# Layer with sigmoid-product attention, gated convolution branch, projections and LayerNorms

A Trainium2 kernel in Tile, and a series of changes to it. Each change is traced through the code, then its result is given.

The kernel processes the sequence in two halves of two 512-column chunks, and splits the fp32 operands of its projections into high and low F32R parts so that three matmuls form one product. Projection, normalization and output work is cut into pieces on a `Fill` list, where every `add` counts the delayed entries down by one. Convolution steps come from `slow` after pieces of cost above 1, and the loop over the items that `weave_attention` orders calls `emit_fill` between them. PE is under `manual_schedule` and follows the order of the code, while the other engines take ready work. Intermediates such as `asb`, `acv`, `pdr` and `mdr` go through DRAM tiles, and the SBUF and PSUM tiles rotate through tagged slots: seven for `st`, one each for `mu`, `sum`, `cu`, `cy` and `ys`. Tile orders a read after the writes that precede it in the code, so the place of each piece on the list decides what it reads.

## The inputs

The reference program's inputs, by name, type and shape:

~~~text
x: float32 [1, 2048, 1024]
ln_in_g: float32 [1024]
ln_in_b: float32 [1024]
w_in: float32 [1, 1024, 9216]
w_sb_proj: float32 [1, 1024, 1024]
conv_w: float32 [1, 31, 1024]
conv_b: float32 [1, 1024]
conv_ln_g: float32 [1, 1024]
conv_ln_b: float32 [1, 1024]
w_cv_proj: float32 [1, 1024, 1024]
w_out: float32 [1, 1024, 1024]
ln_post_g: float32 [1, 1024]
ln_post_b: float32 [1, 1024]
~~~

## The kernel

This version passes the check below.

~~~python
from contextlib import ExitStack
import concourse.bass as bass
import concourse.tile as tile
from concourse import mybir
from concourse.masks import make_identity
from concourse._compat import with_exitstack
F32 = mybir.dt.float32
F32R = mybir.dt.float32r
AF = mybir.ActivationFunctionType
ALU = mybir.AluOpType
P = 128
S = 2048
D = 1024
KB = D // P
CH = 512
NCH = S // CH
HALF = 1024
NPAIR = 8
KW = 31
EPS = 1e-5
ALPHA = 2.0 ** 0.25
QS = 0.125
LOW = 10_000_000
NBW = 4
LEAD = 5.0
LAG = 3
I0 = 1
PACE = 0.8
NQ = 3
W1 = 6
W0 = 3
N1 = 2
O0 = 20
O1 = 5
B0 = 62
N0 = 12
R0 = 17
R1 = 3
QW = 256
COL_Q, COL_K, COL_V, COL_Z, COL_CV, COL_CG, COL_ZC, COL_GS, COL_GC = [i * D for i in range(9)]
@with_exitstack
def layer_kernel(ctx: ExitStack, tc, x, w_in, w_sb, w_cv, w_out, vecs, cw, rows, out):
    nc = tc.nc
    PS = bass.MemoryType.PSUM
    ctx.enter_context(tc.manual_schedule(engines={mybir.EngineType.PE}))
    const = ctx.enter_context(tc.tile_pool(name="const", bufs=1))
    ident = const.tile([P, P], F32, name="ident")
    make_identity(nc, ident)
    ones = const.tile([P, P], F32, name="ones")
    nc.gpsimd.memset(ones, 1.0 / D)
    vec = const.tile([P, 5, KB], F32, name="vec")
    nc.sync.dma_start(out=vec, in_=vecs)
    g_in, b_in, c_b, c_g, c_lb = (vec[:, i, :] for i in range(5))
    cwt = const.tile([P, KB, KW], F32, name="cwt")
    nc.sync.dma_start(out=cwt, in_=cw)
    csum = const.tile([P, KB, (KW + 1) // 2], F32, name="csum")
    nc.vector.tensor_copy(out=csum, in_=cwt[:, :, KW - 1::-2])
    nc.vector.tensor_tensor(out=csum[:, :, :KW // 2], in0=csum[:, :, :KW // 2], in1=cwt[:, :, KW - 2::-2], op=ALU.add)
    mhalf = const.tile([P, 1], F32, name="mhalf")
    nc.gpsimd.memset(mhalf, -0.5)
    mrs = const.tile([P, S // P, 2], F32, name="mrs")
    def dram(shape, dt, name):
        return tc.dram_tile(shape, dt, name=name)
    def dma(dst, src):
        nc.sync.dma_start(out=dst.bitcast(F32) if dst.dtype == F32R else dst,
                          in_=src.bitcast(F32) if src.dtype == F32R else src)
    CM = [(c, m) for c in range(NCH) for m in range(KB)]
    asb = {(c, m): dram([P, CH], F32, f"asb{c}_{m}") for c, m in CM}
    acv = {(c, m): dram([P, CH], F32, f"acv{c}_{m}") for c, m in CM}
    mdr = {(c, m): dram([P, CH], F32, f"mdr{c}_{m}") for c, m in CM}
    pdr = {(c, m): dram([P, CH], F32, f"pdr{c}_{m}") for c, m in CM}
    qdr = {(c, m): dram([2, P, CH], F32R, f"qdr{c}_{m}") for c, m in CM}
    kdr = {(c, m): dram([2, P, CH], F32R, f"kdr{c}_{m}") for c, m in CM}
    vdr = {(c, m, a): dram([P, 4, P], F32R, f"vdr{c}_{m}_{a}") for c, m in CM for a in (0, 1)}
    gat = {(c, m, e): dram([P, CH], F32, f"gat{c}_{m}{e}") for c, m in CM for e in ("s", "c", "z", "b", "u")}
    mud = {c: dram([P, CH], F32, f"mud{c}") for c in range(NCH)}
    xdr = {(c, e): dram([P, KB, CH], F32R, f"xdr{c}_{e}") for c in (2, 3) for e in (0, 1)}
    ydr = {(h, m): dram([P, 2, HALF // 2], F32, f"ydr{h}_{m}") for h in (0, 1) for m in range(KB)}
    ydq = {(h, m): dram([P, 2, HALF // 2], F32, f"ydq{h}_{m}") for h in (0, 1) for m in range(KB)}
    def split(src, hi, lo):
        nc.scalar.activation(hi, src, AF.Copy)
        nc.vector.tensor_tensor(out=lo, in0=src, in1=hi.bitcast(F32), op=ALU.subtract)
    def rsqrt_eps(dst, var, n):
        nc.gpsimd.tensor_scalar(out=dst, in0=var, scalar1=EPS, scalar2=None, op0=ALU.add)
        nc.gpsimd.tensor_tensor(out=dst, in0=dst, in1=mhalf.to_broadcast([P, n]), op=ALU.pow)
    xa = ctx.enter_context(tc.tile_pool(name="xa", bufs=2))
    wp = ctx.enter_context(tc.tile_pool(name="wp", bufs=2))
    sg_p = ctx.enter_context(tc.tile_pool(name="sg", bufs=2))
    cv_p = ctx.enter_context(tc.tile_pool(name="cv", bufs=1))
    sm = ctx.enter_context(tc.tile_pool(name="sm", bufs=4))
    mm_p = ctx.enter_context(tc.tile_pool(name="mmp", bufs=2, space=PS))
    tp_p = ctx.enter_context(tc.tile_pool(name="tpp", bufs=2, space=PS))
    def st(dt=F32):
        return sg_p.tile([P, CH], dt, name="st", tag="st", bufs=7)
    def tpt():
        return tp_p.tile([P, CH], F32, name="tp")
    def load_w(src, col):
        hi = wp.tile([P, KB, P], F32R, name="whi", bufs=2)
        lo = wp.tile([P, KB, P], F32R, name="wlo", bufs=2)
        for g in range(2):
            ks = slice(g * 4, g * 4 + 4)
            raw = wp.tile([P, 4, P], F32, name="wraw", bufs=2)
            nc.sync.dma_start(out=raw, in_=src[col // P][:, ks])
            split(raw, hi[:, ks], lo[:, ks])
        return hi, lo
    class Fill:
        def __init__(self):
            self.pieces = []
            self.blocks = []
            self.later = []
        def add(self, cost, fn):
            self.pieces.append((cost, fn))
            for e in self.later:
                e[0] -= 1
            due = [e[1] for e in self.later if e[0] <= 0]
            self.later = [e for e in self.later if e[0] > 0]
            self.pieces += due
        def delay(self, n, cost, fn):
            self.later.append([n, (cost, fn)])
        def weights(self, n):
            if n < len(self.blocks) and "w" not in self.blocks[n]:
                self.blocks[n]["w"] = load_w(*self.blocks[n]["src"])
        def parts(self, src, col, xs, use, *by):
            b = {"src": (src, col)}
            me = len(self.blocks)
            self.blocks.append(b)
            def chunk(c, acts):
                box = {}
                def piece(g):
                    if g == 0:
                        self.weights(me)
                        box["ps"] = mm_p.tile([P, CH], F32, name="mm")
                        box["by"] = [load(c) for load in by]
                    wh, wl = b["w"]
                    xh, xl = acts()
                    for kb in (2 * g, 2 * g + 1):
                        for n, (l, r) in enumerate(((wh, xh), (wh, xl), (wl, xh))):
                            nc.tensor.matmul(box["ps"], lhsT=l[:, kb], rhs=r[kb], start=(kb == 0 and n == 0),
                                             stop=(kb == KB - 1 and n == 2))
                    if g == 3:
                        with tc.high_priority(offset=500):
                            use(c, box["ps"], *box["by"])
                return [(1.3, lambda g=g: piece(g)) for g in range(4)]
            return [chunk(c, acts) for c, acts in xs], (0, lambda: self.weights(me + 1))
        def extend(self, pieces):
            for p_ in pieces:
                self.add(*p_)
        def soon(self, items, first=1, every=1):
            for k, p_ in enumerate(items):
                self.delay(first + every * k, *p_)
        def block(self, src, col, xs, use, *by, after=None):
            chunks, nxt = self.parts(src, col, xs, use, *by)
            for n, ((c, _), p_) in enumerate(zip(xs, chunks)):
                for g, piece in enumerate(p_):
                    self.add(*piece)
                    if n == 0 and g == 1:
                        self.add(*nxt)
                if after:
                    after(self, c)
        def pair(self, one, two, first=(), freed=((), ())):
            (a, na), (b, nb) = self.parts(*one), self.parts(*two)
            first = list(first)
            if first:
                self.extend(first[:4])
                for g in range(4):
                    self.extend([a[0][g], b[0][g]] + first[4 + 2 * g:6 + 2 * g])
                    if g == 0:
                        self.add(*na)
                for g in range(4):
                    self.extend([a[1][g]] + first[12 + 2 * g:14 + 2 * g])
            else:
                self.extend(a[0][:2] + [na] + a[0][2:])
                self.extend(b[0][:1])
                self.soon(freed[0])
                self.extend(b[0][1:])
                self.extend(a[1])
            self.extend(b[1][:1] + [nb])
            self.soon(freed[1])
            self.extend(b[1][1:])
    xt = {}
    def half(h):
        return (2 * h + 1, 2 * h)
    def xs(h):
        return [(c, lambda c=c: xt[c]) for c in half(h)]
    def prep(c):
        rows_ = []
        def load(j):
            rb = c * 4 + j
            bs = sm.tile([P, 2, 6], F32, name="bs")
            xr = [kv.tile([P, CH], F32, name="xr", tag="k2" if j < 2 else "v2", bufs=8) for _ in range(2)]
            for q in range(2):
                nc.sync.dma_start(out=xr[q], in_=x[rb * P:(rb + 1) * P, q * CH:(q + 1) * CH])
                nc.vector.bn_stats(out=bs[:, q], in_=xr[q])
            nc.vector.bn_aggr(out=mrs[:, rb], in_=bs)
            rsqrt_eps(mrs[:, rb, 1:2], mrs[:, rb, 1:2], 1)
            for q in range(2):
                nc.vector.tensor_scalar(out=xr[q], in0=xr[q], scalar1=mrs[:, rb, 0:1], scalar2=mrs[:, rb, 1:2],
                                        op0=ALU.subtract, op1=ALU.mult)
            rows_.append(xr)
        def turn(kb):
            xh, xl = xa_tile(xt, c)
            tp = tpt()
            for j in range(4):
                nc.tensor.transpose(out=tp[:, j * P:(j + 1) * P],
                                    in_=rows_[j][kb // 4][:, kb % 4 * P:(kb % 4 + 1) * P], identity=ident)
            f = st()
            nc.scalar.activation(f, tp, AF.Identity, scale=g_in[:, kb:kb + 1], bias=b_in[:, kb:kb + 1])
            split(f, xh, xl)
            if c >= 2:
                dma(xdr[c, 0][:, kb], xh)
                dma(xdr[c, 1][:, kb], xl)
        return [(0, lambda j=j: load(j)) for j in range(4)], [(0.44, lambda kb=kb: turn(kb)) for kb in range(KB)]
    def xa_tile(to, key):
        t = [xa.tile([P, CH], F32R, name=n, bufs=2 * KB) for n in ("xh", "xl")]
        hi, lo = to.setdefault(key, ([], []))
        hi.append(t[0])
        lo.append(t[1])
        return t
    def reprep(c):
        def load(kb):
            if kb == 0:
                xt.pop(c)
            for e, t in enumerate(xa_tile(xt, c)):
                dma(t, xdr[c, e][:, kb])
        return [(0, lambda kb=kb: load(kb)) for kb in range(KB)]
    def use_qk(dr, i):
        def use(c, ps):
            hi, lo = st(F32R), st(F32R)
            split(ps, hi, lo)
            dma(dr[c, i][0], hi)
            dma(dr[c, i][1], lo)
        return use
    def block_v(F, i, h):
        vs = {}
        def use(c, ps):
            vs[c] = st()
            nc.scalar.activation(vs[c], ps, AF.Copy)
        def turn(c):
            tp = tpt()
            for j in range(4):
                nc.tensor.transpose(out=tp[:, j * P:(j + 1) * P], in_=vs[c][:, j * P:(j + 1) * P], identity=ident)
            for a in range(2):
                t = st(F32R)
                tv = t.rearrange("p (b e d) -> p b e d", b=4, e=2)
                split(tp.rearrange("p (b e d) -> p b e d", b=4, e=2)[:, :, a], tv[:, :, a], tv[:, :, 1 - a])
                dma(vdr[c, i, a], tv.rearrange("p b e d -> p b (e d)"))
        F.block(w_in, COL_V + i * P, xs(h), use, after=lambda F, c: F.delay(3, 0.44, lambda: turn(c)))
    def silu_to(i, e):
        def use(c, ps):
            s = st()
            nc.scalar.activation(s, ps, AF.Sigmoid)
            nc.vector.tensor_tensor(out=s, in0=ps, in1=s, op=ALU.mult)
            dma(gat[c, i, e], s)
        return use
    def sig_to(i, e):
        def use(c, ps):
            s = st()
            nc.scalar.activation(s, ps, AF.Sigmoid)
            dma(gat[c, i, e], s)
        return use
    def even_odd(t):
        return t.rearrange("p (e n) -> p n e", e=2)
    def block_u(F, m, h):
        sg = {}
        def use_g(c, ps):
            sg[c] = sg_p.tile([P, CH], F32, name="gt", bufs=2)
            nc.scalar.activation(sg[c], ps, AF.Sigmoid)
        def use_v(c, ps):
            u = st()
            nc.vector.tensor_tensor(out=even_odd(u), in0=ps, in1=sg[c], op=ALU.mult)
            dma(gat[c, m, "u"], u)
            if c == 2 * h:
                slow.extend(conv(m, h))
        F.block(w_in, COL_CG + m * P, xs(h), use_g)
        F.block(w_in, COL_CV + m * P, xs(h), use_v)
    H0, H1 = (KW + 1) // 2, KW // 2
    ysum = {}
    HN = HALF // 2
    def conv(m, h):
        n = HN + H1
        def load():
            u = cv_p.tile([P, 2, HN + H0], F32, name="cu")
            for q in range(2):
                dma(u[:, :, q * 256:(q + 1) * 256], gat[2 * h + q, m, "u"].rearrange("p (e n) -> p e n", e=2))
            if h == 1:
                nc.gpsimd.memset(u[:, :, HN:HN + H1], 0.0)
            else:
                dma(u[:, :, HN:HN + H1], gat[2, m, "u"].rearrange("p (e n) -> p e n", e=2)[:, :, :H1])
            return u
        def run():
            u = load()
            for _ in range(4):
                yield
            d0 = cv_p.tile([P, n], F32, name="cd")
            y = cv_p.tile([P, 2, HN], F32, name="cy")
            u0, u1, y0, y1 = u[:, 0], u[:, 1], y[:, 0], y[:, 1]
            nc.vector.tensor_scalar(out=y1, in0=u1[:, :HN], scalar1=csum[:, m, 0:1], scalar2=c_b[:, m:m + 1],
                                    op0=ALU.mult, op1=ALU.add)
            yield
            def tap(dst, src, j, t, first):
                nc.vector.scalar_tensor_tensor(out=dst, in0=src[:, j:j + HN], scalar=t, in1=first, op0=ALU.mult, op1=ALU.add)
            for j in range(1, H0):
                tap(y1, u1, j, csum[:, m, j:j + 1], y1)
                yield
            nc.vector.tensor_tensor(out=d0, in0=u0[:, :n], in1=u1[:, :n], op=ALU.subtract)
            yield
            nc.vector.tensor_tensor(out=u1[:, :n - 1], in0=u0[:, 1:n], in1=u1[:, :n - 1], op=ALU.subtract)
            yield
            for j in range(H0):
                tap(y0, d0, j, cwt[:, m, KW - 1 - 2 * j:KW - 2 * j], y0 if j else y1)
                yield
            for j in range(H1):
                tap(y1, u1, j, cwt[:, m, KW - 2 - 2 * j:KW - 1 - 2 * j], y1)
                yield
            dma(ydr[h, m], y)
            if m == 0:
                ysum[h] = cv_p.tile([P, 2, HN], F32, name="ys")
                nc.vector.tensor_copy(out=ysum[h], in_=y)
            else:
                nc.vector.tensor_tensor(out=ysum[h], in0=ysum[h], in1=y, op=ALU.add)
        return [run()]
    def conv_mean(h):
        def mean(c):
            ps, mu = tpt(), st()
            nc.tensor.matmul(ps, lhsT=ones, rhs=ysum[h][:, :, c % 2 * 256:c % 2 * 256 + 256], start=True, stop=True)
            nc.scalar.activation(mu, ps, AF.Copy)
            dma(mud[c], mu)
        return [lambda c=c: mean(c) for c in half(h)]
    def conv_ln(c):
        nb = CH // P
        box = {}
        hs = slice(c % 2 * 256, c % 2 * 256 + 256)
        h = c // 2
        def copied(ps):
            dst = sg_p.tile([P, CH], F32, name="mu", bufs=1)
            nc.scalar.activation(dst, ps, AF.Copy)
            return dst
        def s2(m):
            y = st()
            dma(y.rearrange("p (e n) -> p e n", e=2), ydr[h, m][:, :, hs])
            nc.vector.tensor_tensor(out=y, in0=y, in1=box["mu"], op=ALU.subtract)
            dma(ydq[h, m][:, :, hs], y.rearrange("p (e n) -> p e n", e=2))
            nc.scalar.activation(y, y, AF.Square)
            if m == 0:
                box["sq"] = sg_p.tile([P, CH], F32, name="sum", bufs=1)
                nc.vector.tensor_copy(out=box["sq"], in_=y)
            else:
                nc.vector.tensor_tensor(out=box["sq"], in0=box["sq"], in1=y, op=ALU.add)
        def m1():
            box["mu"] = sg_p.tile([P, CH], F32, name="mu", bufs=1)
            dma(box["mu"], mud[c])
        def m2():
            ps = tpt()
            for b in range(nb):
                nc.tensor.matmul(ps[:, b:b + 1], lhsT=box["sq"][:, b * P:(b + 1) * P], rhs=ones[:, 0:1], start=True, stop=True)
            v = sm.tile([P, nb], F32, name="var", bufs=2)
            nc.vector.tensor_copy(out=v, in_=ps[:, :nb])
            rsqrt_eps(v, v, nb)
            box["v"] = v
        def m3():
            ps = tpt()
            rb = st()
            nc.vector.tensor_copy(out=rb.rearrange("p (b r) -> p b r", b=nb), in_=box["v"].unsqueeze(2).to_broadcast([P, nb, P]))
            for b in range(nb):
                nc.tensor.matmul(ps[:, b * P:(b + 1) * P], lhsT=rb[:, b * P:(b + 1) * P], rhs=ident, start=True, stop=True)
            box["rs"] = copied(ps)
        def s3(m):
            y, s, z = st(), st(), st()
            dma(y.rearrange("p (e n) -> p e n", e=2), ydq[h, m][:, :, hs])
            dma(z, gat[c, m, "z"])
            nc.vector.tensor_tensor(out=y, in0=y, in1=box["rs"], op=ALU.mult)
            nc.scalar.activation(s, y, AF.Sigmoid, scale=c_g[:, m:m + 1], bias=c_lb[:, m:m + 1])
            nc.scalar.activation(y, y, AF.Identity, scale=c_g[:, m:m + 1], bias=c_lb[:, m:m + 1])
            nc.vector.tensor_tensor(out=y, in0=y, in1=s, op=ALU.mult)
            nc.vector.tensor_tensor(out=z, in0=even_odd(y), in1=z, op=ALU.mult)
            dma(acv[c, m], z)
        wait = [lambda: None] * (W1 if h else W0)
        return ([m1] + wait + [(lambda m=m: s2(m)) for m in range(KB)] + wait + [m2] + wait + [m3]
                + [(lambda m=m: s3(m)) for m in range(KB)])
    def attention(at, kv, lg_p, pv_p):
        dd = at.tile([P, HALF + 1], F32, name="dd", bufs=1)
        nc.gpsimd.memset(dd, 0.0)
        nc.vector.tensor_copy(out=dd[:, 1:129], in_=ident)
        zero = at.tile([P, 1], F32, name="zero", bufs=1)
        nc.gpsimd.memset(zero, 0.0)
        def head(i, a, h):
            k2, v2, qd, ql = {}, {}, {}, {}
            chunks = half(h)
            def load():
                for c in chunks:
                    qs = slice(a * 64, a * 64 + 64)
                    qd[c] = kv.tile([P, CH], F32R, name="qd", bufs=4)
                    for e in range(2):
                        dma(qd[c][e * 64:e * 64 + 64], qdr[c, i][0][qs])
                    ql[c] = kv.tile([64, CH], F32R, name="ql", bufs=4)
                    dma(ql[c], qdr[c, i][1][qs])
                for c in ([1, 0, 2, 3] if h == 0 else [3, 2]):
                    k2[c] = kv.tile([P, CH], F32R, name="k2", bufs=8)
                    for e in range(2):
                        dma(k2[c][e * 64:e * 64 + 64], kdr[c, i][e][qs])
                    v2[c] = kv.tile([P, 4, P], F32R, name="v2", bufs=8)
                    dma(v2[c], vdr[c, i, a])
            po = {}
            steps = []
            for qc in (2 * chunks[0] + 1, 2 * chunks[0], 2 * chunks[1] + 1, 2 * chunks[1]):
                r0 = qc * QW
                pieces = [(r0, HALF), (HALF, S)] if h == 0 else [(r0, S)]
                prev = {}
                for pi, (lo, hi) in enumerate(pieces):
                    steps.append(make_step(i, a, qc, lo, hi, pi == 0, pi == len(pieces) - 1, k2, v2, qd, ql, po, prev,
                                           load if not steps else None))
            return steps
        def make_step(i, a, qc, lo, hi, diag, last, k2, v2, qd, ql, po, prev, load):
            c, q = qc // 2, qc % 2
            hs = slice(a * 64, a * 64 + 64)
            ls = slice(64 - a * 64, 128 - a * 64)
            tiles = {}
            items_l = []
            for j in range(2):
                s0 = lo + (j * P if diag else 0)
                segs = []
                s = s0
                while s < hi:
                    e = min(hi, (s // CH + 1) * CH)
                    segs.append((s, e))
                    s = e
                for n, (s, e) in enumerate(segs):
                    def fn(j=j, s0=s0, s=s, e=e, first=(n == 0), end=(n == len(segs) - 1)):
                        if load and first and j == 0:
                            load()
                        if first:
                            nb = at.tile([P, HALF + 1], F32, name="nb", bufs=NBW)
                            be = at.tile([P, HALF], F32, name="be", bufs=2)
                            tiles[j] = nb, be
                            if diag:
                                nc.gpsimd.memset(nb[:, 0:1], 0.0)
                            else:
                                nc.gpsimd.tensor_copy(out=nb[:, 0:1], in_=prev[j])
                        nb, be = tiles[j]
                        w = e - s
                        kc, ko = s // CH, s % CH
                        js = slice(q * QW + j * P, q * QW + (j + 1) * P)
                        lg = lg_p.tile([P, CH], F32, name="lg")
                        nc.tensor.matmul(lg[:, :w], lhsT=qd[c][:, js], rhs=k2[kc][:, ko:ko + w], start=True, stop=False)
                        nc.tensor.matmul(lg[:, :w], lhsT=ql[c][:, js], rhs=k2[kc][0:64, ko:ko + w], start=False, stop=True)
                        o = s - s0
                        nc.scalar.activation(nb[:, 1 + o:1 + o + w], lg[:, :w], AF.Sigmoid, scale=-QS)
                        nc.scalar.activation(be[:, o:o + w], lg[:, :w], AF.Sigmoid, scale=QS)
                        if end:
                            w = hi - s0
                            n = w if last else w + 1
                            nc.vector.tensor_tensor_scan(
                                out=nb[:, :n], data0=nb[:, :n], data1=dd[:, :n] if diag else zero.to_broadcast([P, n]),
                                initial=1.0, op0=ALU.mult, op1=ALU.add)
                            if not last:
                                prev[j] = nb[:, w:w + 1]
                            nc.vector.tensor_tensor(out=nb[:, :w], in0=nb[:, :w], in1=be[:, :w], op=ALU.mult)
                    items_l.append((0.43 * (e - s) / CH, fn))
            items_t = []
            nt = (hi - lo) // 256
            for t in range(nt):
                box = {}
                def turn(t=t, box=box):
                    tp = tpt()
                    at_ = 0
                    box["mm"] = []
                    for sb in (1, 0):
                        off = t * 256 + sb * P
                        o0 = at_
                        for j in range(2):
                            if diag and j * P > off:
                                continue
                            so = off - (j * P if diag else 0)
                            nc.tensor.transpose(out=tp[:, at_:at_ + P], in_=tiles[j][0][:, so:so + P], identity=ident)
                            at_ += P
                        box["mm"].append((lo + off, o0, at_ - o0))
                    th = at.tile([P, CH], F32R, name="th", bufs=2)
                    tl = at.tile([P, CH], F32R, name="tl", bufs=2)
                    with tc.high_priority(offset=500):
                        split(tp[:, :at_], th[:, :at_], tl[:, :at_])
                    box["t"] = th, tl
                def pv(t=t, box=box):
                    if c not in po:
                        po[c] = pv_p.tile([P, CH], F32, name="pv")
                    o = po[c][:, q * QW:(q + 1) * QW]
                    for n, (s, o0, w) in enumerate(box["mm"]):
                        lv = v2[s // CH][:, (s % CH) // P]
                        for e, tt in enumerate(box["t"]):
                            nc.tensor.matmul(o[:, :w], lhsT=lv, rhs=tt[:, o0:o0 + w],
                                             start=(diag and t == 0 and n == 0 and e == 0),
                                             stop=(last and t == nt - 1 and n == 1 and e == 1))
                    if last and t == nt - 1 and q == 0:
                        with tc.high_priority(offset=500):
                            done(i, a, c, po.pop(c), hs, ls)
                items_t.append(((0.33 if diag and t == 0 else 0.44, turn), (0.33 if diag and t == 0 else 0.44, pv)))
            return items_l, items_t
        def done(i, a, c, ps, hs, ls):
            s, g, z = st(), st(), st()
            nc.scalar.activation(s[hs], ps[ls], AF.Copy)
            dma(z[hs], gat[c, i, "b"][hs])
            nc.vector.tensor_tensor(out=g[hs], in0=ps[hs], in1=s[hs], op=ALU.add)
            nc.vector.tensor_tensor(out=g[hs], in0=g[hs], in1=z[hs], op=ALU.mult)
            dma(asb[c, i][hs], g[hs])
        return head
    def weave_attention(steps):
        ls = []
        pos = 0
        for n, (li, ti) in enumerate(steps):
            for k, it in enumerate(li):
                ls.append((pos + k * len(ti) / len(li) - LEAD, n, it))
            pos += len(ti)
        outl, np_ = [], 0
        queue = []
        pos = 0
        tile_of = []
        for n, (li, ti) in enumerate(steps):
            for t, (turn, pv) in enumerate(ti):
                while np_ < len(ls):
                    p, m, it = ls[np_]
                    if not (m <= n or (p <= pos and 2 * (m + 1) <= 2 * n + NBW)):
                        break
                    outl.append((n, m, it))
                    np_ += 1
                if len(queue) == 2:
                    outl.append((n, n, queue.pop(0)))
                outl.append((n, n, turn))
                queue.append(pv)
                pos += 1
        return outl + [(n, n, it) for it in queue]
    acts = {}
    def load_acts(key, src, c):
        def load(m):
            hi, lo = xa_tile(acts, key)
            raw = st()
            dma(raw, src[c, m])
            split(raw, hi, lo)
        return [(0, lambda m=m: load(m)) for m in range(KB)]
    def branch(n, h):
        def gate(m):
            def load(c):
                g = sg_p.tile([P, CH], F32, name="gt", bufs=2)
                dma(g, gat[c, m, n])
                return g
            return load
        def other(m):
            def load(c):
                a = st()
                dma(a, pdr[c, m])
                return a
            return load
        def use(m):
            def use(c, ps, g, *a):
                o = st()
                nc.vector.tensor_tensor(out=o, in0=ps, in1=g, op=ALU.mult)
                for a_ in a:
                    nc.vector.tensor_tensor(out=o, in0=o, in1=a_, op=ALU.add)
                dma((mdr if a else pdr)[c, m], o)
            return use
        src, bys = (w_sb, [gate]) if n == "s" else (w_cv, [gate, other])
        return [(src, m * P, [(c, lambda c=c: acts[n, c]) for c in half(h)], use(m)) + tuple(b(m) for b in bys)
                for m in range(KB)]
    srcs = {"s": asb, "c": acv, "m": mdr}
    def run(F, blks, freed):
        F.pair(*blks[:2])
        for b in blks[2:-2]:
            F.block(*b)
        F.pair(*blks[-2:], freed=freed)
    def loads(n, h):
        return [load_acts((n, c), srcs[n], c) for c in half(h)]
    def fill_qkv(F, h, i, first=None):
        one = (w_in, COL_K + i * P, xs(h), use_qk(kdr, i))
        two = (w_in, COL_Q + i * P, xs(h), use_qk(qdr, i))
        if first is not None:
            F.pair(one, two, first)
        else:
            F.block(*one)
            F.block(*two)
        block_v(F, i, h)
        F.delay(9, 0, lambda: ready.__setitem__((h, i), True))
    ready = {}
    slow = []
    F = Fill()
    n_done = [0]
    marks = []
    pace = [0]
    def newest():
        return next((i for i in reversed(nc.cur_bb.bb.instructions) if i.engine == mybir.EngineType.DVE), None)
    def slow_step():
        marks.append(newest())
        pace[0] += PACE
        if not slow or pace[0] < 1:
            pace[0] = min(pace[0], 1.0)
            return
        pace[0] -= 1
        with tc.high_priority(offset=-800), tc.issue_after(marks[max(0, len(marks) - 1 - LAG)]):
            while slow and next(slow[0], slow) is slow:
                slow.pop(0)
    def emit_fill(to):
        while n_done[0] < min(to, len(F.pieces)):
            cost, fn = F.pieces[n_done[0]]
            fn()
            n_done[0] += 1
            if cost > 1:
                slow_step()
    with ExitStack() as s2:
        kv = s2.enter_context(tc.tile_pool(name="kv", bufs=2))
        at = s2.enter_context(tc.tile_pool(name="at", bufs=2))
        lg_p = s2.enter_context(tc.tile_pool(name="lgp", bufs=2, space=PS))
        pv_p = s2.enter_context(tc.tile_pool(name="pvp", bufs=2, space=PS))
        head = attention(at, kv, lg_p, pv_p)
        blocks = {"z": (COL_Z, "b"), "c": (COL_ZC, "z"), "g": (COL_GS, "s"), "h": (COL_GC, "c")}
        def args(h, e, m):
            col, dst = blocks[e]
            return w_in, col + m * P, xs(h), (silu_to if e in "zc" else sig_to)(m, dst)
        def other(h, e, m):
            if e == "u":
                block_u(F, m, h)
            else:
                F.block(*args(h, e, m))
        steps, spans = [], []
        norm = conv_mean(1) + conv_ln(3) + conv_ln(2)
        preps = {c: prep(c) for c in range(NCH)}
        for h in (1, 0):
            (rows1, turn1), (rows0, turn0) = preps[2 * h + 1], preps[2 * h]
            if h:
                F.extend(rows1)
                F.add(0, lambda: [F.weights(n) for n in (0, 1)])
                F.extend(rows0)
                fill_qkv(F, h, 0, turn1 + turn0)
            else:
                fill_qkv(F, h, 0, ())
            begin = len(F.pieces) + (6 if h else 0)
            if spans:
                spans.append((spans[-1][1], begin))
            others = [(e, m) for m in range(KB) for e in ("uch" if h else "ucgh")]
            for i in range(NPAIR):
                last = i == NPAIR - 1
                if last:
                    tail = [args(h, *others.pop()), args(h, *others.pop())]
                    if h:
                        F.soon(preps[1][0], 2, 3)
                        F.soon(preps[0][0], R0, R1)
                other(h, "z", i)
                if not last:
                    fill_qkv(F, h, i + 1)
                for _ in range(3 if h else 4):
                    if not others:
                        break
                    other(h, *others.pop(0))
                    if h == 0 and i >= I0:
                        for q in range(NQ):
                            if norm:
                                F.delay(1 + 2 * q, 0.1, norm.pop(0))
                if last:
                    F.pair(*tail, freed=(preps[1][1], preps[0][1]) if h else (reprep(3), reprep(2)))
            end = len(F.pieces)
            if h == 0:
                run(F, [args(1, "g", m) for m in range(KB)], loads("s", 1))
                F.soon([(0.1, it) for it in conv_mean(0) + conv_ln(1) + conv_ln(0)], N0, N1)
                run(F, branch("s", 1), loads("c", 1))
                run(F, branch("c", 1), loads("s", 0))
                end = len(F.pieces) - 40
            np_ = NPAIR - 1 if h else NPAIR
            spans += [(begin + (end - begin) * i // np_, begin + (end - begin) * (i + 1) // np_) for i in range(np_)]
            for i in range(NPAIR):
                for a in range(2):
                    steps += [((0 if h else NPAIR) + i, st_) for st_ in head(i, a, h)]
        pair_of = [p_ for p_, _ in steps]
        items = weave_attention([st_ for _, st_ in steps])
        work = {}
        for n, _, (cost, _) in items:
            work[pair_of[n]] = work.get(pair_of[n], 0) + cost
        seen = {}
        at_fill = 0
        for n, own, (cost, fn) in items:
            p_ = pair_of[n]
            lo, hi = spans[p_]
            k = seen.get(p_, 0)
            seen[p_] = k + cost
            at_fill = max(at_fill, lo + int((hi - lo) * k / work[p_]))
            emit_fill(at_fill)
            o_ = pair_of[own]
            while (1 - o_ // NPAIR, o_ % NPAIR) not in ready:
                at_fill = n_done[0] + 1
                emit_fill(at_fill)
            fn()
    with ExitStack() as s2:
        cp = s2.enter_context(tc.tile_pool(name="cp", bufs=1))
        mo_p = s2.enter_context(tc.tile_pool(name="mo", bufs=4, space=PS))
        bc = cp.tile([P, 4, D], F32, name="bc")
        woh = cp.tile([P, KB, D], F32R, name="woh")
        wol = cp.tile([P, KB, D], F32R, name="wol")
        def load_out(kb):
            raw = cv_p.tile([P, 2 * (HN + H0)], F32, name="raw", tag="cu")[:, :D] if kb % 2 else cv_p.tile([P, D], F32, name="raw", tag="ys")
            nc.sync.dma_start(out=raw, in_=w_out[kb * P:(kb + 1) * P, :])
            split(raw, woh[:, kb], wol[:, kb])
        def load_rows():
            nc.sync.dma_start(out=bc, in_=rows.unsqueeze(0).to_broadcast([P, 4, D]))
            for q in range(2):
                nc.scalar.activation(bc[:, q], bc[:, q], AF.Copy, scale=ALPHA)
        F.delay(B0, 0, load_rows)
        for kb in range(KB):
            F.delay(O0 + O1 * kb, 0, lambda kb=kb: load_out(kb))
        def output(F, c, freed):
            def unit(j, z, q, g, box):
                def fn():
                    rb = c * 4 + j
                    mh, ml = acts["m", c]
                    js = slice(j * P, (j + 1) * P)
                    if q == 0 and g == 0:
                        z.append(cv_p.tile([P, D], F32, name="z", tag="cy") if j % 2 else cp.tile([P, D], F32, name="z"))
                        nc.sync.dma_start(out=z[0], in_=x[rb * P:(rb + 1) * P, :])
                        nc.vector.tensor_scalar(out=z[0], in0=z[0], scalar1=mrs[:, rb, 0:1], scalar2=mrs[:, rb, 1:2],
                                                op0=ALU.subtract, op1=ALU.mult)
                        nc.vector.tensor_tensor(out=z[0], in0=z[0], in1=bc[:, 0], op=ALU.mult)
                        nc.vector.tensor_tensor(out=z[0], in0=z[0], in1=bc[:, 1], op=ALU.add)
                    if g == 0:
                        box["ps"] = mo_p.tile([P, CH], F32, name="mo")
                    ps = box["ps"]
                    qs = slice(q * CH, (q + 1) * CH)
                    for kb in (2 * g, 2 * g + 1):
                        for n, (a, b) in enumerate(((mh, woh), (mh, wol), (ml, woh))):
                            nc.tensor.matmul(ps, lhsT=a[kb][:, js], rhs=b[:, kb, qs], start=(kb == 0 and n == 0),
                                             stop=(kb == KB - 1 and n == 2))
                    if g < 3:
                        return
                    zs = z[0][:, qs]
                    nc.vector.tensor_tensor(out=zs, in0=ps, in1=zs, op=ALU.add)
                    if q == 0:
                        z.append(sm.tile([P, 2, 6], F32, name="bs"))
                    nc.vector.bn_stats(out=z[1][:, q], in_=zs)
                    if q == 1:
                        finish(rb, *z)
                return fn
            def finish(rb, z, bs):
                mv = sm.tile([P, 2], F32, name="mv")
                nc.vector.bn_aggr(out=mv, in_=bs)
                rsqrt_eps(mv[:, 1:2], mv[:, 1:2], 1)
                nc.vector.tensor_scalar(out=z, in0=z, scalar1=mv[:, 0:1], scalar2=mv[:, 1:2],
                                        op0=ALU.subtract, op1=ALU.mult)
                nc.vector.tensor_tensor(out=z, in0=z, in1=bc[:, 2], op=ALU.mult)
                nc.vector.tensor_tensor(out=z, in0=z, in1=bc[:, 3], op=ALU.add)
                nc.sync.dma_start(out=out[rb * P:(rb + 1) * P, :], in_=z)
            for j in range(4):
                z = []
                for q in range(2):
                    box = {}
                    for g in range(4):
                        F.add(1.3, unit(j, z, q, g, box))
                        if j == 3 and q == 1 and g == 0:
                            F.soon(freed)
        run(F, branch("s", 0), loads("m", 1))
        output(F, 3, loads("c", 0)[0])
        output(F, 2, loads("c", 0)[1])
        run(F, branch("c", 0), loads("m", 0))
        output(F, 1, ())
        output(F, 0, ())
        assert not F.later
        emit_fill(len(F.pieces))
def kernel(**inputs):
    import numpy as np
    import concourse.bacc as bacc
    from concourse.bass_utils import run_bass_kernel_spmd
    def chan(v):
        return v.reshape(KB, P).T
    def wblocks(w):
        return w.reshape(KB, P, -1, P).transpose(2, 1, 0, 3)
    a = {n: np.asarray(v) for n, v in inputs.items()}
    ins = {
        "x": a["x"][0, ::-1],
        "w_in": wblocks(a["w_in"][0]),
        "w_sb": wblocks(a["w_sb_proj"][0]),
        "w_cv": wblocks(a["w_cv_proj"][0]),
        "w_out": a["w_out"][0],
        "vecs": np.stack([chan(a["ln_in_g"]), chan(a["ln_in_b"]), chan(a["conv_b"][0]), chan(a["conv_ln_g"][0]),
                          chan(a["conv_ln_b"][0])], axis=1),
        "cw": a["conv_w"][0].T.reshape(KB, P, KW).transpose(1, 0, 2),
        "rows": np.stack([a["ln_in_g"], a["ln_in_b"], a["ln_post_g"][0], a["ln_post_b"][0]]),
    }
    ins = {n: np.ascontiguousarray(v) for n, v in ins.items()}
    nc = bacc.Bacc("TRN2", target_bir_lowering=False, num_devices=1)
    args = [nc.dram_tensor(f"in_{n}", v.shape, mybir.dt.from_np(v.dtype), kind="ExternalInput").ap() for n, v in ins.items()]
    args.append(nc.dram_tensor("out_0", (S, D), F32, kind="ExternalOutput").ap())
    with tile.TileContext(nc) as tc:
        layer_kernel(tc, *args)
    r = run_bass_kernel_spmd(nc, [{f"in_{n}": v for n, v in ins.items()}], core_ids=[0])
    return np.ascontiguousarray(r.results[0]["out_0"][::-1])[None]
~~~

## The check

Each version is built for the chip and then run in the instruction-level simulator with its race detector on. The run must end, and the outputs must be finite and agree with the reference within bounds. A version can fail by a data race (a PSUM bank conflict among them), a semaphore race, a deadlock, NaN or inf, wrong values, a read of memory that it has not written, or a refusal by the build. The simulator fills memory that was never written with NaN and refuses most reads of bytes that still belong to an earlier tile. Tile gives a tile its slot at its first write; tiles of one tag take their slots in the order in which the code first writes them, while other ready work may be reordered; a deadlock over slots is found when the kernel is built.

## Change 1, to the kernel above

~~~diff
--- before.py
+++ after.py
@@ -26,9 +26,8 @@
 LAG = 3
 I0 = 1
 PACE = 0.8
-NQ = 3
+NQ = 2
 W1 = 6
-W0 = 3
 N1 = 2
 O0 = 20
 O1 = 5
@@ -120,7 +119,7 @@
         def weights(self, n):
             if n < len(self.blocks) and "w" not in self.blocks[n]:
                 self.blocks[n]["w"] = load_w(*self.blocks[n]["src"])
-        def parts(self, src, col, xs, use, *by):
+        def parts(self, src, col, xs, use):
             b = {"src": (src, col)}
             me = len(self.blocks)
             self.blocks.append(b)
@@ -130,7 +129,6 @@
                     if g == 0:
                         self.weights(me)
                         box["ps"] = mm_p.tile([P, CH], F32, name="mm")
-                        box["by"] = [load(c) for load in by]
                     wh, wl = b["w"]
                     xh, xl = acts()
                     for kb in (2 * g, 2 * g + 1):
@@ -139,7 +137,7 @@
                                              stop=(kb == KB - 1 and n == 2))
                     if g == 3:
                         with tc.high_priority(offset=500):
-                            use(c, box["ps"], *box["by"])
+                            use(c, box["ps"])
                 return [(1.3, lambda g=g: piece(g)) for g in range(4)]
             return [chunk(c, acts) for c, acts in xs], (0, lambda: self.weights(me + 1))
         def extend(self, pieces):
@@ -148,8 +146,8 @@
         def soon(self, items, first=1, every=1):
             for k, p_ in enumerate(items):
                 self.delay(first + every * k, *p_)
-        def block(self, src, col, xs, use, *by, after=None):
-            chunks, nxt = self.parts(src, col, xs, use, *by)
+        def block(self, src, col, xs, use, after=None):
+            chunks, nxt = self.parts(src, col, xs, use)
             for n, ((c, _), p_) in enumerate(zip(xs, chunks)):
                 for g, piece in enumerate(p_):
                     self.add(*piece)
@@ -374,7 +372,7 @@
             nc.vector.tensor_tensor(out=y, in0=y, in1=s, op=ALU.mult)
             nc.vector.tensor_tensor(out=z, in0=even_odd(y), in1=z, op=ALU.mult)
             dma(acv[c, m], z)
-        wait = [lambda: None] * (W1 if h else W0)
+        wait = [lambda: None] * W1
         return ([m1] + wait + [(lambda m=m: s2(m)) for m in range(KB)] + wait + [m2] + wait + [m3]
                 + [(lambda m=m: s3(m)) for m in range(KB)])
     def attention(at, kv, lg_p, pv_p):
@@ -536,29 +534,24 @@
             split(raw, hi, lo)
         return [(0, lambda m=m: load(m)) for m in range(KB)]
     def branch(n, h):
-        def gate(m):
-            def load(c):
-                g = sg_p.tile([P, CH], F32, name="gt", bufs=2)
-                dma(g, gat[c, m, n])
-                return g
-            return load
-        def other(m):
-            def load(c):
-                a = st()
+        def use_s(m):
+            def use(c, ps):
+                g = st()
+                dma(g, gat[c, m, "s"])
+                nc.vector.tensor_tensor(out=g, in0=ps, in1=g, op=ALU.mult)
+                dma(pdr[c, m], g)
+            return use
+        def use_c(m):
+            def use(c, ps):
+                g, a = st(), st()
+                dma(g, gat[c, m, "c"])
                 dma(a, pdr[c, m])
-                return a
-            return load
-        def use(m):
-            def use(c, ps, g, *a):
-                o = st()
-                nc.vector.tensor_tensor(out=o, in0=ps, in1=g, op=ALU.mult)
-                for a_ in a:
-                    nc.vector.tensor_tensor(out=o, in0=o, in1=a_, op=ALU.add)
-                dma((mdr if a else pdr)[c, m], o)
+                nc.vector.tensor_tensor(out=g, in0=ps, in1=g, op=ALU.mult)
+                nc.vector.tensor_tensor(out=g, in0=g, in1=a, op=ALU.add)
+                dma(mdr[c, m], g)
             return use
-        src, bys = (w_sb, [gate]) if n == "s" else (w_cv, [gate, other])
-        return [(src, m * P, [(c, lambda c=c: acts[n, c]) for c in half(h)], use(m)) + tuple(b(m) for b in bys)
-                for m in range(KB)]
+        src, use = (w_sb, use_s) if n == "s" else (w_cv, use_c)
+        return [(src, m * P, [(c, lambda c=c: acts[n, c]) for c in half(h)], use(m)) for m in range(KB)]
     srcs = {"s": asb, "c": acv, "m": mdr}
     def run(F, blks, freed):
         F.pair(*blks[:2])
~~~

The change lowers `NQ` to 2, gives every `conv_ln` call `W1` waits, and moves the `gat` and `pdr` loads of `branch` from the first matmul piece into `use_s` and `use_c`, on `st` tiles. Two things are to be checked: whether the seven `st` slots serve the new loads without a circular wait, and whether every item of `norm` is emitted before `loads("c", 1)` reads `acv`.

The new `g` and `a` are `st` tiles, one per `use_s` and two per `use_c`. Each is first filled by a load from `gat` or `pdr`, then read by `nc.vector.tensor_tensor`, and `g` ends with its store. The matmuls behind `ps` stand earlier in the code. Neither of the new tiles needs later code before it gives its slot back, so the new loads close no circle in the seven slots.

`norm = conv_mean(1) + conv_ln(3) + conv_ln(2)` holds 2 + 37 + 37 = 76 items, since a `conv_ln` is 19 items and three runs of six waits. For `h == 0`, `others` has 32 entries; `tail` takes two and `i == 0` uses four without popping. The other 26 entries each call `norm.pop(0)` twice, which is 52 items: both means, all of `conv_ln(3)`, and of `conv_ln(2)` only `m1`, six waits and `s2(0)` to `s2(5)`.

The 24 items left over include all eight `s3` of chunk 2. `loads("c", 1)` then reads `acv[2, 0]`, DRAM that was never written, and gets NaN.

Verdict: it produces NaN or inf.

Result: the version produced NaN or inf.

~~~text
NonfiniteError: acv2_0_127 has 65536 nan elements, 100%
~~~

## Change 2, to the kernel above

~~~diff
--- before.py
+++ after.py
@@ -698,9 +698,9 @@
             nc.sync.dma_start(out=bc, in_=rows.unsqueeze(0).to_broadcast([P, 4, D]))
             for q in range(2):
                 nc.scalar.activation(bc[:, q], bc[:, q], AF.Copy, scale=ALPHA)
-        F.delay(B0, 0, load_rows)
+        F.delay(50, 0, load_rows)
         for kb in range(KB):
-            F.delay(O0 + O1 * kb, 0, lambda kb=kb: load_out(kb))
+            F.delay(6 + 7 * kb, 0, lambda kb=kb: load_out(kb))
         def output(F, c, freed):
             def unit(j, z, q, g, box):
                 def fn():
@@ -749,6 +749,7 @@
                         F.add(1.3, unit(j, z, q, g, box))
                         if j == 3 and q == 1 and g == 0:
                             F.soon(freed)
+        F.soon([(0.1, it) for it in conv_ln(0)], 2, 4)
         run(F, branch("s", 0), loads("m", 1))
         output(F, 3, loads("c", 0)[0])
         output(F, 2, loads("c", 0)[1])
~~~

The change schedules `load_rows` and most of the `load_out` pieces earlier, and queues `conv_ln(0)` once more ahead of the last `branch("s", 0)`. Two things are to be checked: whether the second pass finishes its stores to `acv[0, m]` before `loads("c", 0)[1]` reads them, and whether the `raw` tiles take tags `cu` and `ys` only after the last conv reads of those slots.

With `W0 = 3`, `conv_ln(0)` has 28 items, and item p of the second pass is due at add 2 + 4p. Its `s3` are items 20 to 27, so the stores fall at adds 82 to 110. `run(F, branch("s", 0), loads("m", 1))` makes 18 + 36 + 18 = 72 adds and an `output` 32. `loads("c", 0)[1]` is queued after the 29th add of the second `output`, at 133, so it reads at 134 to 141. The first pass, 58 items due at adds 12 to 126, ends within the 144 adds of the two preceding branches, so the `mu` slot is returned before the second `m1`. Both passes read the same `mud[0]` and `ydr` and store equal values.

Even `kb` take tag `ys` from add 6 on; `ysum[0]` was last read by `conv_mean(0)`, due at adds 12 and 14 of `branch("s", 1)`. Odd `kb` take `cu`. Between the queueing of `conv(7, 0)` and the final section lie 8 + 16 + 3 * 64 = 216 pieces of cost 1.3, or 172 steps at `PACE = 0.8`, against 54 per conv. `load_rows` at 50 and the last `load_out` at 55 precede the first output at 73.

Verdict: it passes the check.

Result: the version passed the check.

## Change 3, on top of change 2

~~~diff
--- before.py
+++ after.py
@@ -25,15 +25,10 @@
 LEAD = 5.0
 LAG = 3
 I0 = 1
-PACE = 0.8
+PACE = 0.85
 NQ = 3
 W1 = 6
-W0 = 3
-N1 = 2
-O0 = 20
-O1 = 5
-B0 = 62
-N0 = 12
+N1 = 4
 R0 = 17
 R1 = 3
 QW = 256
@@ -120,7 +115,7 @@
         def weights(self, n):
             if n < len(self.blocks) and "w" not in self.blocks[n]:
                 self.blocks[n]["w"] = load_w(*self.blocks[n]["src"])
-        def parts(self, src, col, xs, use, *by):
+        def parts(self, src, col, xs, use):
             b = {"src": (src, col)}
             me = len(self.blocks)
             self.blocks.append(b)
@@ -130,7 +125,6 @@
                     if g == 0:
                         self.weights(me)
                         box["ps"] = mm_p.tile([P, CH], F32, name="mm")
-                        box["by"] = [load(c) for load in by]
                     wh, wl = b["w"]
                     xh, xl = acts()
                     for kb in (2 * g, 2 * g + 1):
@@ -139,7 +133,7 @@
                                              stop=(kb == KB - 1 and n == 2))
                     if g == 3:
                         with tc.high_priority(offset=500):
-                            use(c, box["ps"], *box["by"])
+                            use(c, box["ps"])
                 return [(1.3, lambda g=g: piece(g)) for g in range(4)]
             return [chunk(c, acts) for c, acts in xs], (0, lambda: self.weights(me + 1))
         def extend(self, pieces):
@@ -148,8 +142,8 @@
         def soon(self, items, first=1, every=1):
             for k, p_ in enumerate(items):
                 self.delay(first + every * k, *p_)
-        def block(self, src, col, xs, use, *by, after=None):
-            chunks, nxt = self.parts(src, col, xs, use, *by)
+        def block(self, src, col, xs, use, after=None):
+            chunks, nxt = self.parts(src, col, xs, use)
             for n, ((c, _), p_) in enumerate(zip(xs, chunks)):
                 for g, piece in enumerate(p_):
                     self.add(*piece)
@@ -374,7 +368,7 @@
             nc.vector.tensor_tensor(out=y, in0=y, in1=s, op=ALU.mult)
             nc.vector.tensor_tensor(out=z, in0=even_odd(y), in1=z, op=ALU.mult)
             dma(acv[c, m], z)
-        wait = [lambda: None] * (W1 if h else W0)
+        wait = [lambda: None] * W1
         return ([m1] + wait + [(lambda m=m: s2(m)) for m in range(KB)] + wait + [m2] + wait + [m3]
                 + [(lambda m=m: s3(m)) for m in range(KB)])
     def attention(at, kv, lg_p, pv_p):
@@ -536,29 +530,24 @@
             split(raw, hi, lo)
         return [(0, lambda m=m: load(m)) for m in range(KB)]
     def branch(n, h):
-        def gate(m):
-            def load(c):
-                g = sg_p.tile([P, CH], F32, name="gt", bufs=2)
-                dma(g, gat[c, m, n])
-                return g
-            return load
-        def other(m):
-            def load(c):
-                a = st()
+        def use_s(m):
+            def use(c, ps):
+                g = st()
+                dma(g, gat[c, m, "s"])
+                nc.vector.tensor_tensor(out=g, in0=ps, in1=g, op=ALU.mult)
+                dma(pdr[c, m], g)
+            return use
+        def use_c(m):
+            def use(c, ps):
+                g, a = st(), st()
+                dma(g, gat[c, m, "c"])
                 dma(a, pdr[c, m])
-                return a
-            return load
-        def use(m):
-            def use(c, ps, g, *a):
-                o = st()
-                nc.vector.tensor_tensor(out=o, in0=ps, in1=g, op=ALU.mult)
-                for a_ in a:
-                    nc.vector.tensor_tensor(out=o, in0=o, in1=a_, op=ALU.add)
-                dma((mdr if a else pdr)[c, m], o)
+                nc.vector.tensor_tensor(out=g, in0=ps, in1=g, op=ALU.mult)
+                nc.vector.tensor_tensor(out=g, in0=g, in1=a, op=ALU.add)
+                dma(mdr[c, m], g)
             return use
-        src, bys = (w_sb, [gate]) if n == "s" else (w_cv, [gate, other])
-        return [(src, m * P, [(c, lambda c=c: acts[n, c]) for c in half(h)], use(m)) + tuple(b(m) for b in bys)
-                for m in range(KB)]
+        src, use = (w_sb, use_s) if n == "s" else (w_cv, use_c)
+        return [(src, m * P, [(c, lambda c=c: acts[n, c]) for c in half(h)], use(m)) for m in range(KB)]
     srcs = {"s": asb, "c": acv, "m": mdr}
     def run(F, blks, freed):
         F.pair(*blks[:2])
@@ -656,8 +645,8 @@
             end = len(F.pieces)
             if h == 0:
                 run(F, [args(1, "g", m) for m in range(KB)], loads("s", 1))
-                F.soon([(0.1, it) for it in conv_mean(0) + conv_ln(1) + conv_ln(0)], N0, N1)
                 run(F, branch("s", 1), loads("c", 1))
+                F.soon([(0.1, it) for it in conv_mean(0) + conv_ln(1)], 2, N1)
                 run(F, branch("c", 1), loads("s", 0))
                 end = len(F.pieces) - 40
             np_ = NPAIR - 1 if h else NPAIR
@@ -691,7 +680,7 @@
         woh = cp.tile([P, KB, D], F32R, name="woh")
         wol = cp.tile([P, KB, D], F32R, name="wol")
         def load_out(kb):
-            raw = cv_p.tile([P, 2 * (HN + H0)], F32, name="raw", tag="cu")[:, :D] if kb % 2 else cv_p.tile([P, D], F32, name="raw", tag="ys")
+            raw = cv_p.tile([P, 2 * (HN + H0)], F32, name="raw", tag="cu")[:, :D]
             nc.sync.dma_start(out=raw, in_=w_out[kb * P:(kb + 1) * P, :])
             split(raw, woh[:, kb], wol[:, kb])
         def load_rows():
~~~

The change retunes constants, uses `W1` waits throughout, loads gates inside `use_s` and `use_c`, puts all `raw` tiles on tag `cu`, and queues `conv_ln(1)` later, leaving one `conv_ln(0)`. Two things are to be checked: whether the single `mu` slot passes between `conv_ln(1)` and `conv_ln(0)` without a circular wait, and whether each `acv[0, m]` is stored before `loads("c", 0)[1]` reads it.

`conv_mean(0) + conv_ln(1)` is 2 + 37 items, item k due at add 2 + 4k, and `branch("c", 1)` makes 72 adds. In the final section, `m3` of `conv_ln(1)` so falls at add 50 and `s3(0)` at 54. `conv_ln(0)` has `m1` at add 2, `s2(6)` at 54 behind that `s3(0)`, and `s2(7)` at 58.

`m1` takes the one `mu` slot, and `s2(6)` and `s2(7)` still have to read it, so the `mu` tile of `copied` in `m3` waits for both. In `s3(0)`, the `st` tile `s` is first written from `y` after the multiply by `box["rs"]`, which is that waiting `mu`. Tag `st` is first written in code order, and the `y` of `s2(6)` comes behind `s`. The circle is `mu`, `s`, `y`, `mu`. Later `use_s` tiles also queue behind `s`, so both `mm` slots stay held and PE stops.

Second, `s3(6)` and `s3(7)` store at 142 and 146, but `acv[0, 6]` and `acv[0, 7]` are read at 140 and 141. That needs a run; the circle already stops the build.

Verdict: it deadlocks.

Result: the version deadlocked.

~~~text
DeadlockException: Deadlock detected!
Tile z_28972 (needed by I-28973, InstDMACopy from kernel.py::701) is waiting for a slot of tag 'cy' of pool 'cv' (bufs=1); all of that tag's slots are held by z_28816.
Tile z_28904 (needed by I-28905, InstDMACopy from kernel.py::701) is waiting for a slot of tag 'z' (without tag= or offset=, a tile's tag is its name) of pool 'cp' (bufs=1); all of that tag's slots are held by z_28696.
Tile mu_28383 (needed by I-28384, InstActivation from kernel.py::330) is waiting for a slot of tag 'mu' (without tag= or offset=, a tile's tag is its name) of pool 'sg' (bufs=1); all of that tag's slots are held by mu_27922.
[cut]
~~~

## Change 4, on top of change 2

~~~diff
--- before.py
+++ after.py
@@ -120,7 +120,7 @@
         def weights(self, n):
             if n < len(self.blocks) and "w" not in self.blocks[n]:
                 self.blocks[n]["w"] = load_w(*self.blocks[n]["src"])
-        def parts(self, src, col, xs, use, *by):
+        def parts(self, src, col, xs, use):
             b = {"src": (src, col)}
             me = len(self.blocks)
             self.blocks.append(b)
@@ -130,7 +130,6 @@
                     if g == 0:
                         self.weights(me)
                         box["ps"] = mm_p.tile([P, CH], F32, name="mm")
-                        box["by"] = [load(c) for load in by]
                     wh, wl = b["w"]
                     xh, xl = acts()
                     for kb in (2 * g, 2 * g + 1):
@@ -139,7 +138,7 @@
                                              stop=(kb == KB - 1 and n == 2))
                     if g == 3:
                         with tc.high_priority(offset=500):
-                            use(c, box["ps"], *box["by"])
+                            use(c, box["ps"])
                 return [(1.3, lambda g=g: piece(g)) for g in range(4)]
             return [chunk(c, acts) for c, acts in xs], (0, lambda: self.weights(me + 1))
         def extend(self, pieces):
@@ -148,8 +147,8 @@
         def soon(self, items, first=1, every=1):
             for k, p_ in enumerate(items):
                 self.delay(first + every * k, *p_)
-        def block(self, src, col, xs, use, *by, after=None):
-            chunks, nxt = self.parts(src, col, xs, use, *by)
+        def block(self, src, col, xs, use, after=None):
+            chunks, nxt = self.parts(src, col, xs, use)
             for n, ((c, _), p_) in enumerate(zip(xs, chunks)):
                 for g, piece in enumerate(p_):
                     self.add(*piece)
@@ -374,7 +373,7 @@
             nc.vector.tensor_tensor(out=y, in0=y, in1=s, op=ALU.mult)
             nc.vector.tensor_tensor(out=z, in0=even_odd(y), in1=z, op=ALU.mult)
             dma(acv[c, m], z)
-        wait = [lambda: None] * (W1 if h else W0)
+        wait = [lambda: None] * 3
         return ([m1] + wait + [(lambda m=m: s2(m)) for m in range(KB)] + wait + [m2] + wait + [m3]
                 + [(lambda m=m: s3(m)) for m in range(KB)])
     def attention(at, kv, lg_p, pv_p):
@@ -536,29 +535,24 @@
             split(raw, hi, lo)
         return [(0, lambda m=m: load(m)) for m in range(KB)]
     def branch(n, h):
-        def gate(m):
-            def load(c):
-                g = sg_p.tile([P, CH], F32, name="gt", bufs=2)
-                dma(g, gat[c, m, n])
-                return g
-            return load
-        def other(m):
-            def load(c):
-                a = st()
+        def use_s(m):
+            def use(c, ps):
+                g = st()
+                dma(g, gat[c, m, "s"])
+                nc.vector.tensor_tensor(out=g, in0=ps, in1=g, op=ALU.mult)
+                dma(pdr[c, m], g)
+            return use
+        def use_c(m):
+            def use(c, ps):
+                g, a = st(), st()
+                dma(g, gat[c, m, "c"])
                 dma(a, pdr[c, m])
-                return a
-            return load
-        def use(m):
-            def use(c, ps, g, *a):
-                o = st()
-                nc.vector.tensor_tensor(out=o, in0=ps, in1=g, op=ALU.mult)
-                for a_ in a:
-                    nc.vector.tensor_tensor(out=o, in0=o, in1=a_, op=ALU.add)
-                dma((mdr if a else pdr)[c, m], o)
+                nc.vector.tensor_tensor(out=g, in0=ps, in1=g, op=ALU.mult)
+                nc.vector.tensor_tensor(out=g, in0=g, in1=a, op=ALU.add)
+                dma(mdr[c, m], g)
             return use
-        src, bys = (w_sb, [gate]) if n == "s" else (w_cv, [gate, other])
-        return [(src, m * P, [(c, lambda c=c: acts[n, c]) for c in half(h)], use(m)) + tuple(b(m) for b in bys)
-                for m in range(KB)]
+        src, use = (w_sb, use_s) if n == "s" else (w_cv, use_c)
+        return [(src, m * P, [(c, lambda c=c: acts[n, c]) for c in half(h)], use(m)) for m in range(KB)]
     srcs = {"s": asb, "c": acv, "m": mdr}
     def run(F, blks, freed):
         F.pair(*blks[:2])
@@ -656,9 +650,8 @@
             end = len(F.pieces)
             if h == 0:
                 run(F, [args(1, "g", m) for m in range(KB)], loads("s", 1))
-                F.soon([(0.1, it) for it in conv_mean(0) + conv_ln(1) + conv_ln(0)], N0, N1)
                 run(F, branch("s", 1), loads("c", 1))
-                run(F, branch("c", 1), loads("s", 0))
+                run(F, branch("c", 1), ((), ()))
                 end = len(F.pieces) - 40
             np_ = NPAIR - 1 if h else NPAIR
             spans += [(begin + (end - begin) * i // np_, begin + (end - begin) * (i + 1) // np_) for i in range(np_)]
@@ -691,7 +684,7 @@
         woh = cp.tile([P, KB, D], F32R, name="woh")
         wol = cp.tile([P, KB, D], F32R, name="wol")
         def load_out(kb):
-            raw = cv_p.tile([P, 2 * (HN + H0)], F32, name="raw", tag="cu")[:, :D] if kb % 2 else cv_p.tile([P, D], F32, name="raw", tag="ys")
+            raw = cv_p.tile([P, 2 * (HN + H0)], F32, name="raw", tag="cu")[:, :D]
             nc.sync.dma_start(out=raw, in_=w_out[kb * P:(kb + 1) * P, :])
             split(raw, woh[:, kb], wol[:, kb])
         def load_rows():
@@ -749,7 +742,11 @@
                         F.add(1.3, unit(j, z, q, g, box))
                         if j == 3 and q == 1 and g == 0:
                             F.soon(freed)
-        F.soon([(0.1, it) for it in conv_ln(0)], 2, 4)
+        norm = conv_mean(0) + conv_ln(1) + conv_ln(0)
+        for k in range(len(norm)):
+            F.delay(8 + 2 * k, 0.1, norm[k])
+        for l in loads("s", 0):
+            F.extend(l)
         run(F, branch("s", 0), loads("m", 1))
         output(F, 3, loads("c", 0)[0])
         output(F, 2, loads("c", 0)[1])
~~~

The change moves all half-0 normalization and `loads("s", 0)` into the final section, sets three waits, loads gates inside `use_s` and `use_c`, and puts every `raw` on tag `cu`. Two things are to be checked: whether `conv_ln(1)` and `conv_ln(0)` store `acv` before `loads("c", 0)` reads it, and whether the `xh` and `xl` slots are free when `loads("s", 0)` fills them.

The sixteen items of `loads("s", 0)` go through `F.extend`, so `branch("s", 0)` occupies adds 17 to 88, the first `output` 89 to 120 and the second 121 to 152. `norm` has 2 + 28 + 28 items, item k due at add 8 + 2k. `s3` of chunk 1 therefore stores at 52 to 66 and `s3` of chunk 0 at 108 to 122. `loads("c", 0)` starts one add after the 29th of each `output`: chunk 1 reads at 118 to 125, chunk 0 at 150 to 157. Every store comes first. `m1` of chunk 0, at 68, also follows the last `s3` of chunk 1, so one `mu` slot serves both.

`xh` and `xl` have `2*KB` = 16 slots each, held by `acts["c", 3]` and `acts["c", 2]`. Their last matmuls are in `run(F, branch("c", 1), ((), ()))`, wholly earlier in the code. Those matmuls need weights and activations loaded earlier in the code and `mm` slots that `use_c` frees, and its `st` tiles precede the `raw` tiles of `load_acts`. The slots come free without help from the new loads, so `split` can fill them.

Verdict: it passes the check.

Result: the version passed the check.

## Change 5, on top of change 4

~~~diff
--- before.py
+++ after.py
@@ -373,7 +373,7 @@
             nc.vector.tensor_tensor(out=y, in0=y, in1=s, op=ALU.mult)
             nc.vector.tensor_tensor(out=z, in0=even_odd(y), in1=z, op=ALU.mult)
             dma(acv[c, m], z)
-        wait = [lambda: None] * 3
+        wait = [lambda: None] * W1
         return ([m1] + wait + [(lambda m=m: s2(m)) for m in range(KB)] + wait + [m2] + wait + [m3]
                 + [(lambda m=m: s3(m)) for m in range(KB)])
     def attention(at, kv, lg_p, pv_p):
@@ -651,7 +651,8 @@
             if h == 0:
                 run(F, [args(1, "g", m) for m in range(KB)], loads("s", 1))
                 run(F, branch("s", 1), loads("c", 1))
-                run(F, branch("c", 1), ((), ()))
+                F.soon([(0.1, it) for it in conv_mean(0) + conv_ln(1)], 2, N1)
+                run(F, branch("c", 1), loads("s", 0))
                 end = len(F.pieces) - 40
             np_ = NPAIR - 1 if h else NPAIR
             spans += [(begin + (end - begin) * i // np_, begin + (end - begin) * (i + 1) // np_) for i in range(np_)]
@@ -742,11 +743,7 @@
                         F.add(1.3, unit(j, z, q, g, box))
                         if j == 3 and q == 1 and g == 0:
                             F.soon(freed)
-        norm = conv_mean(0) + conv_ln(1) + conv_ln(0)
-        for k in range(len(norm)):
-            F.delay(8 + 2 * k, 0.1, norm[k])
-        for l in loads("s", 0):
-            F.extend(l)
+        F.soon([(0.1, it) for it in conv_ln(0)], 2, 4)
         run(F, branch("s", 0), loads("m", 1))
         output(F, 3, loads("c", 0)[0])
         output(F, 2, loads("c", 0)[1])
~~~

The change restores `W1` waits, returns `conv_mean(0)`, `conv_ln(1)` and `loads("s", 0)` to the `branch("c", 1)` run, and queues `conv_ln(0)` every four pieces in the final section. Two things are to be checked: whether every `acv[0, m]` is stored by `s3` before `loads("c", 0)[1]` reads it, and whether `conv_ln(0)` can take the `mu` slot while `conv_ln(1)` finishes.

With `W1 = 6`, `conv_ln(0)` has 37 items, item p due at add 2 + 4p of the final section. Its `s3(m)` is item 29 + m, so its store to `acv[0, m]` stands at add 118 + 4m. `branch("s", 0)` makes 72 adds, the first `output` 32, and the second queues `loads("c", 0)[1]` after its 29th, at 133; `load(m)` is due at 134 + m. For m = 5 the store at 138 precedes the read at 139. For m = 6 the store is at 142 and the read at 140, and for m = 7 they are at 146 and 141.

`conv_ln(1)` ends with `s3(5)` to `s3(7)` at adds 2, 4 and 6, while `m1` of `conv_ln(0)` is due at 2. That load waits for the `mu` slot until `s3(7)` has read `box["rs"]`. `s3(6)` and `s3(7)` take new `st` tiles only, and the new `mu` is first read by `s2(0)` at 30, so this place holds.

Tile orders a read after writes already in the code. `acv[0, 6]` is read with nothing written to it and delivers NaN.

Verdict: it produces NaN or inf.

Result: the version produced NaN or inf.

~~~text
NonfiniteError: acv0_6_117 has 65536 nan elements, 100%
~~~

## Change 6, on top of change 4

~~~diff
--- before.py
+++ after.py
@@ -26,14 +26,7 @@
 LAG = 3
 I0 = 1
 PACE = 0.8
-NQ = 3
-W1 = 6
-W0 = 3
-N1 = 2
-O0 = 20
-O1 = 5
-B0 = 62
-N0 = 12
+NQ = 4
 R0 = 17
 R1 = 3
 QW = 256
~~~

The change raises `NQ` from 3 to 4, so that more `norm` items are queued behind each block, and deletes the constants `W1`, `W0`, `N1`, `O0`, `O1`, `B0` and `N0`. Two things are to be checked: whether no remaining line reads a deleted name, and whether the denser `norm` items still run in list order and obtain their `st`, `mu` and `sum` slots.

In the version it starts from, `conv_ln` builds `wait` as `[lambda: None] * 3`, `load_rows` is delayed by 50, `load_out` by `6 + 7 * kb`, and the final items by `8 + 2 * k`. The places that once used the wait counts and delays now hold literals. `R0`, `R1`, `I0` and `PACE`, which are still read, stay defined.

`norm` has 2 + 28 + 28 = 58 items. Each entry of `others` from `i == 1` on queues up to four, due 1, 3, 5 and 7 adds later, and the shortest block makes 9 adds, so a set is emitted before the next is queued and list order is kept. Fifteen of the 26 such entries empty the list. The first item still follows the `u` block of `i == 1`, at the 656th piece of cost 1.3; the eight convs of `h == 1`, 53 steps each at 0.8 per piece from piece 72, end by piece 604. All `s3` of `conv_ln(3)` precede `m1` of `conv_ln(2)`, so each `mu` and `sum` tile has its last reader before the next is written. `m3` precedes the `s` of `s3`, so every `st` write needs only earlier code.

Verdict: it passes the check.

Result: the version passed the check.
